# A change to a kernel

A Trainium2 kernel in raw Bass. Each change is traced through the code before it is run; then its result is given, and at the end why.

## The inputs

From the reference program:

~~~python
D_MODEL = 1024
BATCH = 1
SEQ = 512
DEPTH = 2
DEC_BATCH = 8
DEC_SEQ = 1
PAST_LEN = 2048
PAGE_SIZE = 128
N_A = DEPTH // 2
N_B = DEPTH - N_A
RWKV_HEAD = 64
RWKV_H = D_MODEL // RWKV_HEAD
DECAY_LORA = 64
AAA_LORA = 64
N_MIX = 6
GN_EPS = 64e-5
MLA_H = 8
QK_NOPE = 128
QK_ROPE = 64
V_HEAD = 128
Q_LORA = 384
KV_LORA = 256
ROPE_THETA = 10000.0
ATTN_SCALE = (QK_NOPE + QK_ROPE) ** -0.5
Q_BLOCK = 128
EPS = 1e-6
kernel_name = "yoco_rwkv7_mla_step"
_drawn_inputs = setup_inputs
def setup_inputs(seed: int = 0) -> dict:
    key = jax.random.key(seed)
    ks = iter(jax.random.split(key, 64))
    def nrm(shape, scale=1.0):
        return jax.random.normal(next(ks), shape, jnp.float32) * scale
    D = D_MODEL
    n_pages = PAST_LEN // PAGE_SIZE
    n_used = DEC_BATCH * n_pages
    n_phys = n_used + n_used // 4
    page_table = jax.random.permutation(next(ks), n_phys)[:n_used].reshape(DEC_BATCH, n_pages).astype(jnp.int32)
    H, K = RWKV_H, RWKV_HEAD
    return {
        "x_prompt": nrm((BATCH, SEQ, D)),
        "x_sample": nrm((DEC_BATCH, DEC_SEQ, D)),
        "c_prompt": nrm((BATCH, D)),
        "c_sample": nrm((DEC_BATCH, D)),
        "state_wkv": nrm((N_A, DEC_BATCH, H, K, K), 0.3),
        "state_shift": nrm((N_A, DEC_BATCH, D)),
        "cache_kv_latent": nrm((n_phys, PAGE_SIZE, KV_LORA)),
        "cache_k_rope": nrm((n_phys, PAGE_SIZE, QK_ROPE)),
        "page_table": page_table,
        "ada_w": nrm((DEPTH, D, 3 * D), 0.5 * D ** -0.5),
        "ada_b": nrm((DEPTH, 3 * D), 0.02),
        "norm_pre": 1.0 + nrm((DEPTH, D), 0.02),
        "norm_post": 1.0 + nrm((DEPTH, D), 0.02),
        "a_mu": jax.random.uniform(next(ks), (N_A, N_MIX, D), jnp.float32),
        "a_w_in": nrm((N_A, 4, D, D), D ** -0.5),
        "a_w0": -2.0 + nrm((N_A, D), 0.5),
        "a_w1": nrm((N_A, D, DECAY_LORA), D ** -0.5),
        "a_w2": nrm((N_A, DECAY_LORA, D), 0.5 * DECAY_LORA ** -0.5),
        "a_a0": nrm((N_A, D), 0.3),
        "a_a1": nrm((N_A, D, AAA_LORA), D ** -0.5),
        "a_a2": nrm((N_A, AAA_LORA, D), 0.5 * AAA_LORA ** -0.5),
        "a_k_k": 0.85 + nrm((N_A, D), 0.02),
        "a_k_a": 1.0 + nrm((N_A, D), 0.02),
        "a_r_k": nrm((N_A, H, K), 0.1),
        "a_gn_w": 1.0 + nrm((N_A, D), 0.02),
        "a_gn_b": nrm((N_A, D), 0.02),
        "a_w_out": nrm((N_A, D, D), D ** -0.5),
        "kv_ada_w": nrm((D, 2 * D), 0.5 * D ** -0.5),
        "kv_ada_b": nrm((2 * D,), 0.02),
        "kv_norm": 1.0 + nrm((D,), 0.02),
        "kv_w_a": nrm((D, KV_LORA + QK_ROPE), D ** -0.5),
        "kv_a_norm": 1.0 + nrm((KV_LORA,), 0.02),
        "kv_w_b": nrm((KV_LORA, MLA_H, QK_NOPE + V_HEAD), KV_LORA ** -0.5),
        "b_w_in": nrm((N_B, D, Q_LORA + MLA_H * V_HEAD), D ** -0.5),
        "b_q_norm": 1.0 + nrm((N_B, Q_LORA), 0.02),
        "b_w_q": nrm((N_B, Q_LORA, MLA_H, QK_NOPE + QK_ROPE), Q_LORA ** -0.5),
        "b_w_out": nrm((N_B, MLA_H * V_HEAD, D), (MLA_H * V_HEAD) ** -0.5),
    }
def setup_inputs(seed=0):
    import zlib
    import numpy as np
    out = dict(_drawn_inputs(seed))
    spreads = {}
    factors = {'norm_post': 4.63, 'a_gn_w': 6.062, 'a_gn_b': 6.429, 'kv_norm': 3.155, 'b_q_norm': 6.515}
    for name, (base, spread) in spreads.items():
        noise = np.random.default_rng([zlib.crc32(name.encode()), seed]).standard_normal(out[name].shape)
        drawn = base * np.exp(spread * noise) if base else spread * noise
        out[name] = __import__('jax').numpy.asarray(drawn.astype(out[name].dtype))
    for name, factor in factors.items():
        out[name] = (out[name] * factor).astype(out[name].dtype)
    return out
~~~

## The kernel

This version passes the check below. Parts that the changes do not touch are left out, as marked.

~~~python
from contextlib import ExitStack
import numpy as np
import concourse.bass as bass
from concourse import mybir
F32 = mybir.dt.float32
I32 = mybir.dt.int32
ALU = mybir.AluOpType
ACT = mybir.ActivationFunctionType
AX_X = mybir.AxisListType.X
P = 128
D = 1024
KT = D // P
T = 512
NS = 8
N = T + NS
HALF = N // 2
# ... lines 17 to 29 left out
ROPE = 64
# ... lines 31 to 39 left out
(V_PRE0, V_PRE1, V_POST0, V_POST1, V_MU, V_W0, V_A0, V_KK, V_KA, V_RK, V_GNW, V_GNB, V_KVN) = (
    0, 1, 2, 3, 4, 10, 11, 12, 13, 14, 15, 16, 17)
NVEC = 18
ADA_COLS = 512
ADA_GROUPS = 8 * D // ADA_COLS
ADA_MT = ADA_COLS // P
MOD_TILES = 8 * KT
M_SH0, M_SC0, M_G0, M_SH1, M_SC1, M_G1, M_SHK, M_SCK = (KT * i for i in range(8))
E05 = float(np.exp(np.float32(-0.5)))
ADA_FIRST = 4
ADA_PAIRS = PAIRS
# ... lines 51 to 56 stand in the diff
        def sb(name, shape, dt=F32):
            return ctx.enter_context(nc.sbuf_tensor(name, shape, dt))
        def sem(name):
            return ctx.enter_context(nc.semaphore(name))
        ring = sb("ring", [P, 3, 4096])
        R0 = sb("R0", [P, KT, N])
        R1 = sb("R1", [P, KT, N])
        R2 = sb("R2", [P, KT, N])
        XM = sb("XM", [P, 4, KT, N])
        vecs = sb("vecs", [P, NVEC, KT])
        ident = sb("ident", [P, P])
        ones = sb("ones", [P, P])
        cT = sb("cT", [P, KT, 1 + NS])
        adab = sb("adab", [P, MOD_TILES])
        mod = sb("mod", [P, MOD_TILES, 1 + NS])
        A0 = sb("A0", [P, KT, 1 + NS])
        decbuf = sb("decbuf", [P, 8, PAIRS, NS])
        arena = sb("arena", [P, ARENA])
# ... lines 75 to 83 left out
        cutX = cutter(ring[:, 2, :], 4096)
# ... lines 85 to 93 left out
        omka, nw0, na0 = cutA(KT), cutA(KT), cutA(KT)
        lhid = cutA(N)
        lora2 = cutA(2 * P).rearrange("p (s e) -> p s e", s=2)
        stat = arena[:, ARENA - N:ARENA]
        SAx = cutA(192)
        rhs = cutA(P)
        SS = [cutA(P) for _ in range(2)]
        Sout = rhs
        AR = [cutA(2 * T).rearrange("p (c a t) -> p c a t", c=NCH, a=2) for _ in range(2)]
        Vx = [cutA(TT * 192).rearrange("p (c x) -> p c x", c=TT) for _ in range(2)]
        BK = [cutA(2 * T).rearrange("p (a c j) -> p a c j", a=2, c=TT) for _ in range(2)]
# ... lines 105 to 111 stand in the diff
        cum, cumx = cut2(N), sg
        ecum, einv = cut0(N), cut2(N)
        kkT, sqk = cut2(N), cut2(N)
        tmb = sqk
# ... lines 116 to 122 stand in the diff
        shin = ring[:, 2, KT * P:KT * P + KT * NS].rearrange("p (k n) -> p k n", k=KT)
        shout = ring[:, 2, 1200:1200 + KT * (1 + NS)].rearrange("p (k n) -> p k n", k=KT)
        pj = ctx.enter_context(nc.psum_tensor("pj", [P, 2, 2, 512], F32))
        bk = ctx.enter_context(nc.psum_tensor("bk", [P, 4, 512], F32))
        pjs = [pj[:, s, :, 0:HALF] for s in range(2)]
        def two(ap):
            return ap.rearrange("p (a n) -> p a n", a=2)
        Sd = XM[:, 0, :, :].rearrange("p k n -> p (k n)")[:, 0:HD * HD].rearrange("p (i j) -> p i j", i=HD)
        Wd1 = XM[:, 1, :, :].rearrange("p k n -> p (k n)")[:, 0:HD * HD].rearrange("p (i j) -> p i j", i=HD)
        Wd2 = XM[:, 2, :, :].rearrange("p k n -> p (k n)")[:, 0:HD * HD].rearrange("p (i j) -> p i j", i=HD)
        Y = XM[:, 3, :, :]
# ... lines 134 to 146 left out
        shared = arena[:, 0:2 * N + 10 * ROPE + 4 * 384]
# ... lines 148 to 165 left out
        drow = shared[0:H, 0:PAST + 1]
        dval = shared[0:H, PAST + 4:PAST + 4 + KVL]
        dmx, dnm, dden, drc = (shared[0:H, PAST + 4 + KVL + i:PAST + 5 + KVL + i] for i in range(4))
        prT = cutB((NPAGES + 1) * H).rearrange("p (g h) -> p g h", g=NPAGES + 1)
        PN = rtmp[:, 0:T]
        PTb = st[:, 0:T].rearrange("p (b q) -> p b q", b=TT)
        ckr = kvg
        cutD = cutter(qa.rearrange("p a n -> p (a n)"), QT * N)
        dturn = cutD(6 * P).rearrange("p (q j) -> p q j", q=6)
        dq = cutD(6 * HD).rearrange("p (q j) -> p q j", q=6)
        sa = cutD(HD)
        yd = cutD(HD)
        wr, dot = cutD(HD), cutD(1)
# ... lines 179 to 185 stand in the diff
        CK = [x.rearrange("p (t c) -> p t c", t=NPAGES) for x in CKg]
        CR = [x.rearrange("p (t c) -> p t c", t=NPAGES) for x in CRg]
        qag = qa.rearrange("p a n -> p (a n)")
        KC = [x.rearrange("p (a k) -> p a k", a=2) for x in (ring[:, 2, 3072:4096], qag[:, 0:1024])]
        KR = [decbuf[:, :, :, :].rearrange("p a b c -> p (a b c)")[0:ROPE], qag[0:ROPE, 1024:1536]]
        WO = [ring[:, 0, :], R1g[:, 0:4096]]
# ... lines 192 to 203 stand in the diff
        s_adr, s_adt = sem("ada_rows_stored"), sem("ada_rows_turned")
        s_ada_mm = sem("ada_products_done")
        s_ada_out = sem("ada_tiles_stored")
        s_sq = sem("squares_ready")
        s_ss = sem("square_sums_done")
        s_ms = sem("mean_squares_ready")
        s_rstd = sem("rstd_ready")
        s_xm = sem("mixed_input_ready")
        s_l1 = sem("lora1_loaded")
        s_hid = sem("lora_hidden_products")
# ... lines 214 to 263 left out
        s_lt = sem("late_ada_rows_turned")
# ... lines 265 to 313 left out
        s_ckr = sem("decode_new_row_moved")
        s_do = sem("decode_output_done")
        s_y = sem("result_stored")
        LATE = ADA_FIRST + ADA_PAIRS
        stream = [("ada", LATE), ("w_out", 0), ("w_out", 1), ("ada", LATE + 1), ("ada", LATE + 2), ("ada", LATE + 3),
                  ("b_w_in", 0), ("b_w_in", 1), ("b_w_in", 2), ("kv_w_a", 0), ("w_q", 0), ("w_q", 1), ("uk", 0)]
        SI = {key: n for n, key in enumerate(stream)}
        NADA = ADA_GROUPS - LATE
        SPL = 4
        NQ_O, NQ_R, NQ_A = 0, KT + 1, 2 * KT + 1
# ... lines 324 to 330 stand in the diff
        def scored(n):
            return 5 * (n // TT) + n % TT + 1
        def used(n):
            name, g = stream[n]
            if name == "ada":
                return s_wu, g - LATE + 1
            return {"w_out": (s_om, KT) if g else (s_ow, 1), "kv_w_a": (s_kvm, 5), "b_w_in": (s_bm, QT + 4 * g),
                    "w_q": (s_bm, B_K if g else B_PE), "uk": (s_bm, B_L + 1)}[name]
        block = ctx.enter_context(nc.Block())
        def counter(eng, own):
            count = {}
            def mark(ins, s=None):
                s = own if s is None else s
                count[id(s)] = count.get(id(s), 0) + 1
                ins.then_inc(s, 1)
                return s, count[id(s)]
            def then(ins, s=None):
                eng.wait_ge(*mark(ins, s))
            return then, mark
        def store_state(sp, m):
            sp.wait_ge(s_Soa, m + 1)
            for h in range(2):
                sp.dma_start(o["wkv_p"][2 * m + h], Sout[h * HD:(h + 1) * HD, h * HD:(h + 1) * HD]).then_inc(s_Sst, 16)
# ... lines 354 to 360 stand in the diff
                    sp.dma_start(R0[:, :, :], d["xT"]).then_inc(s_x, 16)
                if g >= 2:
                    sp.wait_ge(s_ada_mm, g - 1)
                sp.dma_start(ring[:, g % 2, :], d["ada"][g]).then_inc(s_ada[g % 2], 16)
            def pair_weights(m):
                sp.dma_start(ring[:, m % 2, :], d["w_in"][m]).then_inc(s_pw[m % 2], 16)
                sp.dma_start(lora2[:, m % 2, :], d["lora2"][m]).then_inc(s_pw[m % 2], 16)
            def ada_group(j):
                sp.dma_start(ring[:, j % 2, :], d["ada"][ADA_FIRST + j]).then_inc(s_adl[j % 2], 16)
            def load(n):
                name, g = stream[n]
                src = d[name][g]
                sp.dma_start(ring[:, n % 3, 0:src.shape[1]], src).then_inc(s_w[n % 3], 16)
            for m in range(2):
                sp.wait_ge(s_ada_mm, ADA_FIRST - 1 + m)
                pair_weights(m)
            for m in range(PAIRS):
# ... lines 378 to 383 left out
                sp.wait_ge(s_ada_mm, ADA_FIRST + m + 1)
# ... lines 385 to 421 left out
        def _(act):
            then, mark = counter(act, s_act)
            A = nc.scalar.activation
            nc.scalar.preload_act_table_set("natural_log_exp_and_others")
            for name, dst in (("scanm", scanm), ("maskM", maskM), ("lowm", lowm), ("lv1", lv1), ("lvm", lvm),
                              ("id64", id64), ("bones", bones)):
                act.dma_start(dst, d[name]).then_inc(s_mask, 16)
            act.dma_start(lora1, d["lora1"]).then_inc(s_l1, 16)
            act.dma_start(shin, d["shiftT"]).then_inc(s_l1, 16)
            act.dma_start(ptab[:, :], d["page_table"]).then_inc(s_pt, 16)
            act.dma_start(prow[:, :], d["prow"]).then_inc(s_pt, 16)
            def first_ada_rows(g):
# ... lines 434 to 440 stand in the diff
            first_ada_rows(1)
            act.wait_ge(s_ms, 1)
            then(A(stat, stat, ACT.Ln))
            mark(A(stat, stat, ACT.Exp, scale=-0.5), s_rstd)
            first_ada_rows(2)
            first_ada_rows(3)
            act.wait_ge(s_a0, 1)
            for k in range(KT // 2, KT):
                last = A(R1[:, k, 0:T], R1[:, k, 0:T], ACT.Identity, scale=A0[:, k, 0:1], bias=mod[:, M_SH0 + k, 0:1])
                mark(last, s_ha)
# ... lines 451 to 457 left out
            mark(A(two(lhid)[LORA:P], pjs[1][LORA:P], ACT.Identity), s_hida)
            def prep(m, part):
                v = m % 2
                if part == "r":
# ... lines 462 to 467 left out
                    mark(A(two(rT), pjs[0], ACT.Identity), s_ra)
                if part == "k":
# ... lines 470 to 472 left out
                    mark(A(two(kT), pjs[1], ACT.Identity))
                    mark(A(two(sqk), pjs[1], ACT.Square, scale=vecs[:, V_KK, m:m + 1]), s_ra)
                if part == "v":
                    act.wait_ge(s_pjm, NUSE * m + U_V + 1)
                    mark(A(two(vT), pjs[0], ACT.Identity), s_ra)
# ... lines 478 to 500 left out
                if part == "tv":
                    act.wait_ge(s_pjm, NUSE * m + U_TV + 1)
                    act.wait_ge(s_zero, 1)
                    mark(A(Vx[v].rearrange("p c (h x) -> p c h x", x=HD)[:, :, 0:3:2, :],
                           pj[:, 0, 0, :].rearrange("p (c h x) -> p c h x", c=TT, h=2), ACT.Identity), s_ra)
                if part == "tb":
                    act.wait_ge(s_pjm, NUSE * m + U_TB + 1)
                    mark(A(BK[v].rearrange("p a c j -> p a (c j)"), pj[:, 1, :, :], ACT.Identity), s_ra)
            def scan(m, ch):
                pr = slice((ch % 2) * C, (ch % 2) * C + C)
                n = 4 * (NCH * m + ch)
                act.wait_ge(s_sc, n + 1)
                if ch == 0 and m >= 1:
                    act.wait_ge(s_Sst, 32 * m)
                mark(A(rhs[pr], bk[pr, 3, 0:P], ACT.Copy, scale=-1.0), s_sce)
                act.wait_ge(s_sc, n + 2)
                mark(A(SAx[pr].rearrange("p (h x) -> p h x", x=HD)[:, 0:3:2, :],
                       bk[pr, 0, 0:P].rearrange("p (h x) -> p h x", h=2), ACT.Identity), s_sce)
            def norm(m):
# ... lines 520 to 526 stand in the diff
                mark(A(ysq, yc, ACT.Square), s_gna)
                act.wait_ge(s_gnp, 2 * m + 2)
                then(A(ysq, bk[:, 1, :], ACT.Ln, scale=1.0 / HD, bias=GN_EPS))
                mark(A(ysq, ysq, ACT.Exp, scale=-0.5), s_gna)
            for part in ("r", "k", "wa", "v", "kk", "cum", "g", "tv", "tb"):
                prep(0, part)
            for m in range(PAIRS):
                more = m + 1 < PAIRS
                if more:
                    for part in ("r", "k", "wa", "v"):
                        prep(m + 1, part)
# ... lines 538 to 553 left out
            def ada_rows(i):
                act.wait_ge(s_wu, i + 1)
                mark(A(laterow, late_rows(i), ACT.Identity), s_lr)
            def ada_tiles(i):
                act.wait_ge(s_lt, i + 1)
                for t in range(ADA_MT):
                    n = ADA_MT * (LATE + i) + t
                    mark(A(mod[:, n, :], bk[:, 1, 9 * t:9 * t + 9], ACT.Identity, bias=adab[:, n:n + 1]), s_adb)
            act.wait_ge(s_dt, 1)
            mark(A(dturn[0:HD, 0:4, :], pj[0:HD, 0, 0, :].rearrange("p (q j) -> p q j", q=4), ACT.Identity))
            then(A(dturn[0:HD, 4:6, :], pj[0:HD, 0, 1, 0:256].rearrange("p (q j) -> p q j", q=2), ACT.Identity), s_dta)
            for hp in range(2):
                act.dma_start(dq[hp * HD:(hp + 1) * HD], dturn[0:HD, :, hp * HD:(hp + 1) * HD]).then_inc(s_dq, 16)
            def out_tile(layer, t):
                act.wait_ge(s_om, KT * layer + t + 1)
                if t < SPL:
                    ps, sq, y = pj[:, t % 2, 0, :], SQ[:, t, 0:T], Y[:, t, 0:T]
# ... lines 571 to 573 left out
                mark(A(y, ps, ACT.Identity), s_oa)
            def out_rows(layer):
                act.wait_ge(s_ow, layer + 1)
                mark(A(orow, bk[0:NS, 3, :], ACT.Identity), s_owa)
            def out_rows_turned(layer):
                act.wait_ge(s_odt, layer + 1)
                ps = bk[:, 3, 0:SPL * NS].rearrange("p (t s) -> p t s", t=SPL)
                mark(A(Y[:, 0:SPL, T:N], ps, ACT.Identity))
# ... lines 582 to 616 left out
            for k in range(KT // 2, KT):
                mark(A(H1[:, k, 0:T], HN[:, k, 0:T], ACT.Identity, scale=A0[:, k, 0:1], bias=mod[:, M_SH1 + k, 0:1]), s_hha)
            ada_rows(3)
            ada_tiles(3)
            for t in range(QT + KT):
                act.wait_ge(s_bm, t + 1)
                if t < QT:
                    mark(A(two(SQ[:, t, :]), pjs[t % 2], ACT.Square), s_nq)
                    mark(A(two(qa[:, t, :]), pjs[t % 2], ACT.Identity), s_ba)
# ... lines 626 to 633 left out
            for t in range(5):
# ... lines 635 to 641 left out
                mark(A(ckvT[:, :, t * P:t * P + n], bk[:, 2, 0:2 * n].rearrange("p (a n) -> p a n", a=2), ACT.Identity))
                mark(A(kpeT[:, t * P:t * P + n], bk[:, 2, 2 * n:3 * n], ACT.Identity), s_kvs)
# ... lines 644 to 646 left out
            for t in range(H):
                act.wait_ge(s_bm, B_Q + t + 1)
                mark(A(two(QN[:, t, :]), pjs[(B_Q + t) % 2], ACT.Identity), s_ba)
# ... lines 650 to 653 left out
            for t in range(H):
                act.wait_ge(s_bm, base + t + 1)
                mark(A(KN[:, t, :], pj[:, t % 2, 0, :], ACT.Identity), s_ba)
            for t in range(2 * TT):
                act.wait_ge(s_bm, base + H + t + 1)
                mark(A(VN[:, t // 2, (t % 2) * 512:(t % 2) * 512 + 512], bk[:, t % 2, :], ACT.Identity), s_ba)
            act.wait_ge(s_bm, base + H + 2 * TT + 1)
            mark(A(qlat, bk[:, 2, 0:2 * H * NS].rearrange("p (a h s) -> p a h s", a=2, h=H), ACT.Identity), s_ba)
# ... lines 662 to 666 left out
            def rows_turned(n):
# ... lines 668 to 670 left out
                mark(A(PTb[:, 0:n % TT + 1, :], bk[:, 1, 0:w].rearrange("p (b q) -> p b q", q=P), ACT.Identity), s_pa1)
            def cache_turned(n):
# ... lines 673 to 675 left out
                mark(A(KC[n % 2], pj[:, 0, :, :], ACT.Identity), s_kta)
# ... lines 677 to 679 left out
            def weights_turned(s):
                act.wait_ge(s_dpt, s + 1)
                act.wait_ge(s_dv, s)
                mark(A(prT[:, 0:NPAGES, :], bk[:, 3, 0:P].rearrange("p (g h) -> p g h", h=H), ACT.Identity))
                mark(A(prT[0:1, NPAGES, :], bk[0:1, 3, P:P + H], ACT.Identity), s_dpa)
# ... lines 685 to 696 left out
            out_tile(1, 0)
            weights_turned(NS - 1)
            for t in range(1, SPL):
                out_tile(1, t)
            out_rows(1)
            out_tile(1, SPL)
            out_rows_turned(1)
            for t in range(SPL + 1, KT):
                out_tile(1, t)
            rstd(st)
# ... lines 707 to 728 stand in the diff
                    pe.wait_ge(s_sq, 1)
                    for k in range(KT):
                        for a in range(2):
                            last = mm(pj[:, 0, a, 0:HALF], ones[:, :], R2[:, k, a * HALF:(a + 1) * HALF],
                                      start=(k == 0), stop=(k == KT - 1))
                    last.then_inc(s_ss, 1)
            first_ada_turn(ADA_FIRST - 1)
            pe.wait_ge(s_l1, 32)
            for e in range(2):
                pe.wait_ge(s_xm, e + 1)
                for k in range(KT):
                    for a in range(2):
                        last = mm(pj[e * LORA:(e + 1) * LORA, e, a, 0:HALF], lora1[:, k, e * LORA:(e + 1) * LORA],
                                  XM[:, e, k, a * HALF:(a + 1) * HALF], start=(k == 0), stop=(k == KT - 1))
                last.then_inc(s_hid, 1)
            def project(m, e, k0=0, k1=KT):
                s = e % 2
                if k0 == 0:
# ... lines 747 to 765 left out
                w = ring[:, m % 2, :].rearrange("p (e k c) -> p e k c", e=4, k=KT)
                for k in range(k0, k1):
                    for a in range(2):
                        last = mm(pj[:, s, a, 0:HALF], w[:, e, k, :], XM[:, e, k, a * HALF:(a + 1) * HALF],
                                  start=(k == 0), stop=(k == KT - 1))
                if k1 == KT:
                    last.then_inc(s_pjm, 1)
            def lora(m, e):
# ... lines 774 to 778 left out
                for a in range(2):
                    last = mm(pj[:, e, a, 0:HALF], lora2[r, m % 2, :], lhid[r, a * HALF:(a + 1) * HALF],
                              start=True, stop=True)
                last.then_inc(s_pjm, 1)
            def head_sums(m, which):
# ... lines 784 to 789 left out
                for a in range(2):
                    last = mm(pj[:, which, a, 0:HALF], bones, x[:, a * HALF:(a + 1) * HALF], start=True, stop=True)
                last.then_inc(s_pjm, 1)
            def turn_v(m):
                pe.wait_ge(s_rd, 3 * m + 1)
                for t in range(TT):
                    last = tr(pj[:, 0, 0, t * P:(t + 1) * P], vT[:, t * P:(t + 1) * P], ident[:, :])
                last.then_inc(s_pjm, 1)
            def turn_bk(m):
                pe.wait_ge(s_pd, 5 * m + 5)
                pe.wait_ge(s_rd, 3 * m + 3)
                for a, x in ((0, cum), (1, sqk)):
                    for t in range(TT):
                        last = tr(pj[:, 1, a, t * P:(t + 1) * P], x[:, t * P:(t + 1) * P], ident[:, :])
                last.then_inc(s_pjm, 1)
            def chunk_products(m, half):
                v = m % 2
                if half == 1:
# ... lines 808 to 811 left out
                elif m >= 1:
                    pe.wait_ge(s_gna, 3 * m)
                for h in range(2):
                    r = slice(h * HD, (h + 1) * HD)
                    for u in range(4):
                        t, cp = 2 * half + u // 2, u % 2
                        ch = 2 * t + cp
                        for a, x in ((0, Bt), (1, Kt_)):
                            c0 = (u // 2) * 256 + a * P
                            last = mm(bk[cp * C:(cp + 1) * C, 2 * half + h, c0:c0 + P], x[r, ch * C:(ch + 1) * C],
# ... lines 822 to 834 left out
                for b in range(BLK):
                    for cp in range(2):
                        r = slice(cp * C, (cp + 1) * C)
                        last = mm(bk[r, out, b * C:(b + 1) * C], lhsT[r, b, :], rhs_[r, b, :], start=True, stop=True)
                return last
            def level_z(m, l):
                pe.wait_ge(s_Te, (NLEV + 1) * m + l + 1)
                blocks(0, Mab, Tt).then_inc(s_Z, 1)
            def level_t(m, l):
                pe.wait_ge(s_Ze, NLEV * m + l + 1)
# ... lines 845 to 871 stand in the diff
                pr = slice(cp * C, (cp + 1) * C)
                n = NCH * m + ch
                both = lambda x: x.rearrange("p (h x) -> p h x", x=HD)[:, 0:3:2, :]
                pe.wait_ge(s_Se, n + m + 1)
                if ch == 0:
                    pe.wait_ge(s_Te, (NLEV + 1) * (m + 1))
                mm(bk[pr, 3, 0:P], AR[v][:, ch, 0, :], SS[ch % 2], start=True, stop=False)
                for h in range(2):
                    last = mm(bk[pr, 3, h * HD:(h + 1) * HD], MM[pr, h * TT + t, 2, :],
                              Vx[v][pr, t, h * P:h * P + HD], start=False, stop=(h == 1))
# ... lines 882 to 898 left out
                last.then_inc(s_sc, 1)
            def norm(m):
                pe.wait_ge(s_gna, 3 * m + 1)
                mm(bk[:, 0, :], bones, yc, start=True, stop=True).then_inc(s_gnp, 1)
                ada_turn(m)
                pe.wait_ge(s_Se, (NCH + 1) * (m + 1))
                tr(bk[:, 3, 0:P], SS[0], ident[:, :]).then_inc(s_So, 1)
                if m + 1 < PAIRS:
                    chunk_products(m + 1, 1)
                pe.wait_ge(s_gna, 3 * m + 2)
# ... lines 909 to 924 stand in the diff
            project(0, 1)
            lora(0, 0)
            lora(0, 1)
            project(0, 2)
            head_sums(0, 0)
            project(0, 3)
            turn_v(0)
            head_sums(0, 1)
            chunk_products(0, 1)
            turn_bk(0)
            for m in range(PAIRS):
# ... lines 936 to 942 left out
                for l in range(NLEV):
                    level_z(m, l)
                    if more:
                        if l == 0:
                            project(m + 1, 1, 0, KT // 2)
                        if l == 1:
                            project(m + 1, 1, KT // 2, KT)
                            lora(m + 1, 0)
                        if l == 2:
                            lora(m + 1, 1)
                            project(m + 1, 2, 0, KT // 2)
                        if l == 3:
# ... lines 955 to 962 stand in the diff
                    if more and ch == 0:
                        head_sums(m + 1, 0)
                    if more and ch == 4:
                        turn_v(m + 1)
                    if more and ch == 5:
                        head_sums(m + 1, 1)
                norm(m)
                if more:
                    turn_bk(m + 1)
            pe.wait_ge(s_yT, PAIRS)
            pe.wait_ge(s_Soa, PAIRS)
            pe.wait_ge(s_pp, 3 * PAIRS)
            for q in range(6):
                last = tr(pj[0:HD, 0, q // 4, (q % 4) * P:(q % 4 + 1) * P], decbuf[:, q, :, :].rearrange("p m s -> p (m s)"),
                          ident[:, :])
# ... lines 978 to 990 stand in the diff
                return mm(bk[:, 3, 0:NS], ones[:, :], src[:, k, T:N], start=(k == 0), stop=last)
            def out_weights(layer, g):
                if layer == 0:
                    n = SI[("w_out", g)]
                    arrived(n)
                    w = ring[:, n % 3, :]
                else:
                    w = WO[g]
                    pe.wait_ge(s_bw[g], 16)
                return w.rearrange("p (k e) -> p k e", k=KT)
            def out_tile(layer, t, src):
# ... lines 1002 to 1004 left out
                elif layer == 0 and t == 1:
                    pe.wait_ge(s_lr, 1)
                if t < SPL:
                    for k in range(KT):
                        last = mm(pj[:, t % 2, 0, :], w[:, k, :], src[:, k, 0:T], start=(k == 0), stop=(k == KT - 1))
                else:
                    for k in range(KT):
                        for a in range(2):
                            last = mm(pj[:, t % 2, a, 0:HALF], w[:, k, :], src[:, k, a * HALF:(a + 1) * HALF],
# ... lines 1014 to 1020 left out
            def turn_out_rows(layer):
                pe.wait_ge(s_owa, layer + 1)
                for t in range(SPL):
                    last = tr(bk[:, 3, t * NS:(t + 1) * NS], orow[:, t * P:(t + 1) * P], ident[0:NS, 0:NS])
# ... lines 1025 to 1038 left out
            tr(pj[:, 1, 1, 0:HD], ydt[0:HD, :], ident[0:HD, 0:HD]).then_inc(s_ydt, 1)
# ... lines 1040 to 1060 left out
            for t in range(QT + KT):
# ... lines 1062 to 1066 left out
                w = ring[:, n % 3, 0:KT * wid].rearrange("p (k e) -> p k e", k=KT)
# ... lines 1068 to 1071 left out
                for k in range(KT):
                    for a in range(2):
                        last = mm(pj[:, t % 2, a, 0:HALF], w[:, k, e * P:(e + 1) * P], H1[:, k, a * HALF:(a + 1) * HALF],
# ... lines 1075 to 1084 left out
            kw = ring[:, n % 3, 0:KT * 384].rearrange("p (k e) -> p k e", k=KT)
            pe.wait_ge(s_hh, 3)
            def kv_turn(t):
# ... lines 1088 to 1091 left out
                for a in range(3):
                    last = tr(bk[:, 2, a * c:(a + 1) * c], kvn[0:c, t, a * P:(a + 1) * P], ident[0:c, 0:c])
# ... lines 1094 to 1106 left out
            for u in range(16):
                n = SI[("w_q", u // 8)]
                arrived(n)
                w = ring[:, n % 3, 0:QT * D].rearrange("p (k e) -> p k e", k=QT)
# ... lines 1111 to 1113 left out
                elif u < 8:
                    pe.wait_ge(s_ba, B_Q + u - 1)
                elif u < 12:
# ... lines 1117 to 1122 left out
                for k in range(QT):
                    for a in range(2):
                        last = mm(out[:, a, :], w[:, k, e * P:(e + 1) * P], qa[:, k, a * HALF:(a + 1) * HALF],
# ... lines 1126 to 1129 left out
            uk = ring[:, n % 3, 0:2048].rearrange("p (a e) -> p a e", a=2)
            ukT = ring[:, n % 3, 2048:4096].rearrange("p (h c) -> p h c", h=H)
            pe.wait_ge(s_bd, KT + 3)
            for h in range(H):
                if h >= 2:
                    pe.wait_ge(s_ba, B_PE + h - 1)
                for a in range(2):
                    last = mm(pj[:, h % 2, 0, :], uk[:, a, h * P:(h + 1) * P], ckvT[:, a, 0:T], start=(a == 0), stop=(a == 1))
# ... lines 1138 to 1161 left out
            def turn_rows(n):
                pe.wait_ge(s_sd2, n + 1)
                pe.wait_ge(s_pa1, n)
                for b in range(n % TT + 1):
                    last = tr(bk[:, 1, b * P:(b + 1) * P], PN[:, b * P:(b + 1) * P], ident[:, :])
# ... lines 1167 to 1175 left out
            def turn_cache(n):
# ... lines 1177 to 1182 left out
                for k in range(4):
                    ks = slice(k * P, (k + 1) * P)
                    for a in range(2):
                        tr(pj[:, 0, a, ks], CK[v][:, 4 * g + k, a * P:(a + 1) * P], ident[:, :])
                    last = tr(pj[0:ROPE, 1, 0, ks], CR[v][:, 4 * g + k, :], ident[:, :])
                last.then_inc(s_kt, 1)
            def cache_scores(n):
# ... lines 1190 to 1193 left out
                out = pj[0:H, 1, 1, :]
# ... lines 1195 to 1204 left out
            def turn_weights(s):
                pe.wait_ge(s_dsa, s + 1)
                pe.wait_ge(s_dvd, s)
                for g in range(NPAGES):
                    tr(bk[:, 3, g * H:(g + 1) * H], drow[:, g * P:(g + 1) * P], ident[0:H, 0:H])
                tr(bk[0:1, 3, P:P + H], drow[:, PAST:PAST + 1], ident[0:H, 0:H]).then_inc(s_dpt, 1)
# ... lines 1211 to 1218 left out
            def turn_values(s):
# ... lines 1220 to 1222 left out
                for a in range(2):
                    last = tr(bk[:, 3, a * H:(a + 1) * H], dval[:, a * P:(a + 1) * P], ident[0:H, 0:H])
# ... lines 1225 to 1259 left out
                              start=(a == 0), stop=(a == 1))
            last.then_inc(s_do, 1)
            pe.wait_ge(s_pog, H + 1)
            out_rows(1, OG)
            out_tile(1, SPL, OG)
            turn_out_rows(1)
            for t in range(SPL + 1, KT):
                out_tile(1, t, OG)
            finish_sums(1)
        @block.gpsimd
# ... lines 1270 to 1276 stand in the diff
            then(G.memset(SAx[:, HD:2 * HD], 0.0), s_zero)
            then(G.memset(Vx[0][:, :, HD:2 * HD], 0.0), s_zero)
            then(G.memset(Vx[1][:, :, HD:2 * HD], 0.0), s_zero)
            pool.wait_ge(s_r2, 1)
            for k in range(KT):
                then(G.tensor_scalar(XM[:, 3, k, :], R2[:, k, :], vecs[:, V_MU + 3, k:k + 1], None, ALU.mult))
                last = G.tensor_tensor(XM[:, 3, k, :], XM[:, 3, k, :], R1[:, k, :], ALU.add)
                if k < KT - 1:
                    mark(last)
            then(last, s_xmp)
            for m in range(PAIRS):
                v = m % 2
                col = lambda n: vecs[:, n, m:m + 1]
# ... lines 1290 to 1328 left out
            for s_ in range(3):
                gather_keys(s_)
            pool.wait_ge(s_bm, B_L + 1)
            gather_latents(2)
            for s_ in range(3, NS):
                pool.wait_ge(s_dv, s_ - 2)
                gather_latents(s_)
                gather_keys(s_)
            add_squares(1)
        @block.vector
# ... lines 1339 to 1345 stand in the diff
                                     bk[:, 2 + g % 2, 0:36].rearrange("p (t n) -> p t n", n=9),
                                     adab[:, ADA_MT * g:ADA_MT * (g + 1)].unsqueeze(2).to_broadcast([P, ADA_MT, 9]),
                                     ALU.add), s_ada_out)
            ada(0)
            dve.wait_ge(s_ss, 1)
            then(V.tensor_scalar(two(stat), pjs[0], 1.0 / D, EPS, ALU.mult, ALU.add), s_ms)
            dve.wait_ge(s_rstd, 1)
            dve.wait_ge(s_x, 16)
            then(V.tensor_tensor(R1[:, :, :], R0[:, :, :], stat.unsqueeze(1).to_broadcast([P, KT, N]), ALU.mult))
            for g in range(1, ADA_FIRST):
# ... lines 1356 to 1358 left out
            then(V.tensor_tensor(A0[:, :, :], A0[:, :, :],
                                 vecs[:, V_PRE0, :].unsqueeze(2).to_broadcast([P, KT, 9]), ALU.mult), s_a0)
# ... lines 1361 to 1371 left out
            for n, (e, dst) in enumerate(((4, 0), (5, 1), (2, 2), (0, 0), (1, 1))):
                if n >= 3:
                    dve.wait_ge(s_hid, n - 2)
                for k in range(KT):
                    last = V.scalar_tensor_tensor(XM[:, dst, k, :], R2[:, k, :], vecs[:, V_MU + e, k:k + 1],
# ... lines 1377 to 1384 left out
            def prep(m, part):
                v = m % 2
                col = lambda n: vecs[:, n, m:m + 1]
# ... lines 1388 to 1423 left out
            def masks(m, half):
                if m == 0:
                    dve.wait_ge(s_store, 16)
                for h in range(2):
                    n = 2 * half + h
                    dve.wait_ge(s_M, 5 * m + 2 * (1 - half) + h + 1)
                    b0 = h * TT + 2 * half
# ... lines 1431 to 1433 left out
            def level_one(m):
                dve.wait_ge(s_M, 5 * m + 5)
                then(V.tensor_tensor(Mab.rearrange("p (h b) t -> p h b t", h=2),
# ... lines 1437 to 1439 left out
                for x, dst, a in ((MM[:, :, 0, :], Tt, 1), (Mab, Tm, 0)):
# ... lines 1441 to 1465 left out
            def ada_between(j):
                g = ADA_FIRST + j
                dve.wait_ge(s_adt, ADA_FIRST + j + 1)
                mark(V.tensor_tensor(mod[:, ADA_MT * g:ADA_MT * (g + 1), :],
                                     pj[:, 0, 1, 0:36].rearrange("p (t n) -> p t n", n=9),
                                     adab[:, ADA_MT * g:ADA_MT * (g + 1)].unsqueeze(2).to_broadcast([P, ADA_MT, 9]),
                                     ALU.add), s_ada_out)
            def norm(m):
# ... lines 1474 to 1483 left out
                then(V.tensor_scalar(yc, yc, vecs[:, V_GNW, m:m + 1], vecs[:, V_GNB, m:m + 1], ALU.mult, ALU.add))
# ... lines 1485 to 1532 left out
            then(V.tensor_tensor(r1d, pj[:, 1, 1, 0:HD].rearrange("p (m s) -> p m s", m=PAIRS), bc(vecs[:, V_GNW, :]), ALU.mult))
            then(V.tensor_tensor(r1d, r1d, bc(vecs[:, V_GNB, :]), ALU.add))
# ... lines 1535 to 1549 left out
            def residual(layer, gate, post):
                n = mean(D)
                then(V.tensor_tensor(A0[:, :, :], mod[:, gate:gate + KT, :], b9(vecs[:, post, :]), ALU.mult))
# ... lines 1553 to 1564 left out
            def scales(a, sc, g):
                then(V.tensor_scalar(a[:, :, :], mod[:, sc:sc + KT, :], 1.0, None, ALU.add))
                then(V.tensor_tensor(a[:, :, :], a[:, :, :], b9(vecs[:, g, :]), ALU.mult))
# ... lines 1568 to 1578 left out
            dve.wait_ge(s_adb, ADA_MT * NADA)
# ... lines 1580 to 1623 left out
            def cache_turned(n):
# ... lines 1625 to 1627 left out
                mark(V.tensor_copy(KR[n % 2], pj[0:ROPE, 1, 0, :]), s_ktd)
            def scores_stored(n):
# ... lines 1630 to 1633 left out
                mark(V.tensor_copy(drow[:, g * 512:(g + 1) * 512], pj[0:H, 1, 1, :]), s_dse)
# ... lines 1635 to 1678 left out
def host_layout(i):
# ... lines 1680 to 1692 left out
    r["cT"] = np.ascontiguousarray(c.T.reshape(KT, P, 1 + NS).transpose(1, 0, 2))
# ... lines 1694 to 1696 left out
    r["adab"] = np.ascontiguousarray(np.concatenate([i["ada_b"][0], i["ada_b"][1], i["kv_ada_b"]]).reshape(MOD_TILES, P).T)
# ... lines 1698 to 1700 left out
    r["vecs"] = np.ascontiguousarray(np.stack([v.reshape(KT, P).T for v in vs], 1))
# ... lines 1702 to 1728 left out
    r["qng"] = np.ascontiguousarray(i["b_q_norm"][0].reshape(QT, P).T)
    r["page_table"] = np.ascontiguousarray(np.repeat(i["page_table"].T, PAGE // 16, axis=0))
    r["cache_c"] = i["cache_kv_latent"].reshape(-1, NPAGES * KVL)
    r["cache_r"] = i["cache_k_rope"].reshape(-1, NPAGES * ROPE)
    inv = f(ROPE_THETA) ** (-np.arange(ROPE // 2, dtype=f) / f(ROPE // 2))
    pos = np.concatenate([np.arange(T), np.full(NS, PAST)]).astype(f)
    ang = pos[:, None] * inv[None, :]
    cs = np.concatenate([np.cos(ang), np.cos(ang)], 1).astype(f)
    sn = np.concatenate([-np.sin(ang), np.sin(ang)], 1).astype(f)
    r["cosT"], r["sinT"] = (np.concatenate([a.T, a.T], 0).copy() for a in (cs, sn))
    r["cosN"], r["sinN"] = (np.ascontiguousarray(np.concatenate([a, np.zeros((5 * P - N, ROPE), f)], 0)
# ... lines 1740 to 1745 stand in the diff
    r["maskM"] = np.concatenate([t > s, t >= s, t > s, t >= s], 1).astype(f)
    r["lowm"] = (t < s).astype(f)
    off = lambda a, b, m: (a // (2 * m) == b // (2 * m)) & (a % (2 * m) >= m) & (b % (2 * m) < m)
    r["lv1"] = np.stack([off(s, t, 1), off(t, s, 1)], 1).astype(f)
    r["lvm"] = np.stack([off(t, s, m) for m in LEVELS], 1).astype(f)
    r["id64"] = (s == t).astype(f)
    hb = np.arange(P) // HD
    r["bones"] = (hb[:, None] == hb[None, :]).astype(f)
    r["scanm"] = np.broadcast_to(np.where(np.arange(N) < T, np.arange(N) % C != 0, False).astype(f), (P, N)).copy()
    return r
OUTS = {"shift": (P, KT, 1 + NS), "wkv_p": (2 * PAIRS, HD, HD), "wkv_s": (P, HD, HD), "ckv": (N, KVL),
# ... lines 1757 to 1773 left out
~~~

## The check

Each version is built for the chip and then run in the instruction-level simulator with its race detector on. The run must end, and the outputs must be finite and agree with the reference within bounds. A version can fail by a data race, a semaphore race, a deadlock, NaN or inf, wrong values, a read of memory that it has not written, or a refusal by the build. The simulator fills memory that was never written with NaN and refuses most reads of bytes that still belong to an earlier tile.

## Change 1, to the kernel above

~~~diff
--- before.py
+++ after.py
@@ -51,6 +51,7 @@
 U_R, U_K, U_W, U_A, U_V, U_SS, U_G, U_TV, U_BO, U_TB = range(10)
 NUSE = 10
 ARENA = 9580
+G32 = 32
 def build(nc, d, o):
     ctx = ExitStack()
     with ctx:
@@ -105,7 +106,7 @@
         pc = cutA(2 * NCH).rearrange("p (s c) -> p s c", s=2)
         MM = cutX(BLK * 256).rearrange("p (b q t) -> p b q t", b=BLK, q=4)
         Mab, Tm, Tt, Zt = (cutX(BLK * C).rearrange("p (b t) -> p b t", b=BLK) for _ in range(4))
-        adarow = Mab.rearrange("p b t -> p (b t)")[0:9]
+        adarow = Mab.rearrange("p b t -> p (b t)")
         rT, kT, vT, bT, kmT = (cut0(N) for _ in range(5))
         wa = cut0(2 * N).rearrange("p (a n) -> p a n", a=2)
         sg, aT = wa[:, 0, :], wa[:, 1, :]
@@ -116,7 +117,7 @@
         gT = [cut2(N) for _ in range(2)]
         bon = [cut2(N) for _ in range(2)]
         Bt, Kt_ = cutA(T), cutA(T)
-        arow = [ring[0:9, 2, 2048 + 512 * i:2560 + 512 * i] for i in range(2)]
+        arow = [ring[:, 2, 2048 + 512 * i:2560 + 512 * i] for i in range(2)]
         yc = Zt.rearrange("p b t -> p (b t)")
         ysq = Tm.rearrange("p b t -> p (b t)")
         lora1 = ring[:, 2, 0:KT * P].rearrange("p (k e) -> p k e", k=KT)
@@ -179,7 +180,7 @@
         bst, bag, rsd = cutD(6), cutD(2), cutD(1)
         ydt = cutD(P)
         orow = shared[0:NS, 1680:1680 + 512]
-        laterow = shared[0:9, 2192:2192 + 512]
+        laterow = shared[:, 2192:2192 + 512]
         R1g = R1[:, :, :].rearrange("p a b -> p (a b)")
         CKg = [R1g[:, 0:4096], ring[:, 1, :], ring[:, 0, :]]
         CRg = [ring[:, 2, i * 1024:(i + 1) * 1024] for i in range(3)]
@@ -192,12 +193,14 @@
         ptab = sb("ptab", [P, NS], I32)
         pidx = sb("pidx", [P, NS], I32)
         prow = sb("prow", [P, 1])
+        sel = sb("sel", [P, 9])
         s_const = sem("constants_loaded")
         s_mask = sem("masks_loaded")
         s_x = sem("x_loaded")
         s_ada = [sem("ada_group_loaded0"), sem("ada_group_loaded1")]
         s_adl = [sem("ada_group_between_pairs0"), sem("ada_group_between_pairs1")]
         s_a0 = sem("input_scale_ready")
+        s_bz = sem("ada_banks_cleared")
         s_ha = sem("input_tiles_by_act")
         s_r2 = sem("shift_difference_ready")
         s_xmp = sem("mixed_input_by_pool")
@@ -324,7 +327,7 @@
         NQ_O1 = NQ_A + QT
         B_Q, B_PE, B_K, B_V, B_L = 11, 19, 27, 35, 43
         def late_rows(i):
-            return pj[0:9, 1, 0, :] if i == 0 else bk[0:9, 0, :]
+            return pj[:, 1, 0, :] if i == 0 else bk[:, 0, :]
         def rope_slot(u):
             return pjs[u % 2] if (u - 8) // 2 % 2 == 0 else bk[:, 2 * (u % 2):2 * (u % 2) + 2, 0:HALF]
         NSTEP = TT * H
@@ -354,7 +357,8 @@
         @block.sync
         def _(sp):
             for name, dst in (("cT", cT[:, :, :]), ("ident", ident[:, :]), ("ones", ones[:, :]),
-                              ("vecs", vecs[:, :, :]), ("adab", adab[:, :])):
+                              ("vecs", vecs[:, :, :]), ("adab", adab[:, :]),
+                              ("sel", sel[:, :])):
                 sp.dma_start(dst, d[name]).then_inc(s_const, 16)
             for g in range(ADA_FIRST):
                 if g == 1:
@@ -434,7 +438,7 @@
                 act.wait_ge(s_ada_mm, g + 1)
                 if g >= 2:
                     act.wait_ge(s_adt, g - 1)
-                mark(A(arow[g % 2], bk[0:9, g % 2, :], ACT.Identity), s_adr)
+                mark(A(arow[g % 2], bk[:, g % 2, :], ACT.Identity), s_adr)
             first_ada_rows(0)
             act.wait_ge(s_x, 16)
             mark(A(R2[:, :, :], R0[:, :, :], ACT.Square), s_sq)
@@ -520,7 +524,7 @@
                 act.wait_ge(s_sc, 4 * NCH * (m + 1))
                 mark(A(yc, bk[:, 2, :], ACT.Identity), s_gna)
                 act.wait_ge(s_ada_mm, ADA_FIRST + m + 1)
-                mark(A(adarow, pj[0:9, 0, 1, :], ACT.Identity), s_adr)
+                mark(A(adarow, pj[:, 0, 1, :], ACT.Identity), s_adr)
                 act.wait_ge(s_So, m + 1)
                 mark(A(Sout, bk[:, 3, 0:P], ACT.Identity), s_Soa)
                 act.wait_ge(s_gnd, m + 1)
@@ -707,22 +711,30 @@
         @block.tensor
         def _(pe):
             mm, tr = nc.tensor.matmul, nc.tensor.transpose
-            pe.wait_ge(s_const, 80)
+            pe.wait_ge(s_const, 96)
+            def ada_half(out, w, i):
+                for j in range(4):
+                    k = 4 * i + j
+                    last = mm(out[j * G32:j * G32 + 9, :], cT[:, k, :], w[:, k, :], start=(i == 0), stop=(i == 1))
+                return last
+            def ada_columns(out, rows_):
+                for t in range(ADA_MT):
+                    last = mm(out[:, 9 * t:9 * t + 9], rows_[:, t * P:(t + 1) * P], sel[:, :], start=True, stop=True)
+                return last
             def first_ada_turn(g):
                 pe.wait_ge(s_adr, g + 1)
                 if g >= 2:
                     pe.wait_ge(s_ada_out, g - 1)
-                for t in range(ADA_MT):
-                    last = tr(bk[:, 2 + g % 2, 9 * t:9 * t + 9], arow[g % 2][:, t * P:(t + 1) * P], ident[0:9, 0:9])
-                last.then_inc(s_adt, 1)
+                ada_columns(bk[:, 2 + g % 2, :], arow[g % 2]).then_inc(s_adt, 1)
             for g in range(ADA_FIRST):
                 pe.wait_ge(s_ada[g % 2], 16 * (g // 2 + 1))
                 if g >= 2:
                     pe.wait_ge(s_adr, g - 1)
                 w = ring[:, g % 2, :].rearrange("p (k e) -> p k e", k=KT)
-                for k in range(KT):
-                    last = mm(bk[0:9, g % 2, :], cT[:, k, :], w[:, k, :], start=(k == 0), stop=(k == KT - 1))
-                last.then_inc(s_ada_mm, 1)
+                if g < 2:
+                    pe.wait_ge(s_bz, 2)
+                ada_half(bk[:, g % 2, :], w, 0)
+                ada_half(bk[:, g % 2, :], w, 1).then_inc(s_ada_mm, 1)
                 if g >= 1:
                     first_ada_turn(g - 1)
                 if g == 1:
@@ -845,27 +857,24 @@
                 blocks(2, Tm, Zt).then_inc(s_T, 1)
                 if l < NLEV - 1:
                     blocks(1, Zt, Tm).then_inc(s_T, 1)
-            def ada_slice(m, k):
-                if k == 0:
+            def ada_slice(m, i):
+                if i == 0:
                     pe.wait_ge(s_adl[m % 2], 16 * (m // 2 + 1))
                     pe.wait_ge(s_rd, 3 * m + 4 if m + 1 < PAIRS else 3 * m + 3)
                     pe.wait_ge(s_ada_out, ADA_FIRST + m)
                 w = ring[:, m % 2, :].rearrange("p (k e) -> p k e", k=KT)
-                last = mm(pj[0:9, 0, 1, :], cT[:, k, :], w[:, k, :], start=(k == 0), stop=(k == KT - 1))
-                if k == KT - 1:
+                last = ada_half(pj[:, 0, 1, :], w, i)
+                if i == 1:
                     last.then_inc(s_ada_mm, 1)
             def fill(m, ch, gap):
                 if ch < 3 and m + 1 < PAIRS:
                     k = 2 + 2 * ch + gap
                     project(m + 1, 3, k, k + 1)
-                k = 2 * (ch - 3) + gap if ch < 6 else ch
-                if ch >= 3 and (ch < 6 or gap == 0):
-                    ada_slice(m, k)
+                if ch in (3, 4) and gap == 0:
+                    ada_slice(m, ch - 3)
             def ada_turn(m):
                 pe.wait_ge(s_adr, ADA_FIRST + m + 1)
-                for t in range(ADA_MT):
-                    last = tr(pj[:, 0, 1, 9 * t:9 * t + 9], adarow[:, t * P:(t + 1) * P], ident[0:9, 0:9])
-                last.then_inc(s_adt, 1)
+                ada_columns(pj[:, 0, 1, :], adarow).then_inc(s_adt, 1)
             def scan(m, ch):
                 v = m % 2
                 t, cp = ch // 2, ch % 2
@@ -909,16 +918,16 @@
                 mm(bk[:, 1, :], bones, ysq, start=True, stop=True).then_inc(s_gnp, 1)
             def arrived(n):
                 pe.wait_ge(s_w[n % 3], 16 * (n // 3 + 1))
-            def late_ada(i, k0, k1):
+            def late_ada(i, i0, i1):
                 n = SI[("ada", LATE + i)]
-                if k0 == 0:
+                if i0 == 0:
                     arrived(n)
                     if i == 0:
                         pe.wait_ge(s_ra, 7 * PAIRS)
                 w = ring[:, n % 3, :].rearrange("p (k e) -> p k e", k=KT)
-                for k in range(k0, k1):
-                    last = mm(late_rows(i), cT[:, k, :], w[:, k, :], start=(k == 0), stop=(k == KT - 1))
-                if k1 == KT:
+                for half in range(i0, i1):
+                    last = ada_half(late_rows(i), w, half)
+                if i1 == 2:
                     last.then_inc(s_wu, 1)
             pe.wait_ge(s_mask, 112)
             project(0, 0)
@@ -955,8 +964,8 @@
                             project(m + 1, 2, KT // 2, KT)
                         if l == 4:
                             project(m + 1, 3, 0, 2)
-                    elif l >= 1:
-                        late_ada(0, 2 * (l - 1), 2 * l)
+                    elif l in (1, 2):
+                        late_ada(0, l - 1, l)
                     level_t(m, l)
                 for ch in range(NCH):
                     scan(m, ch)
@@ -978,13 +987,11 @@
             last.then_inc(s_dt, 1)
             def ada(i):
                 pe.wait_ge(s_lr, i)
-                late_ada(i, 0, KT)
+                late_ada(i, 0, 2)
             def ada_turn(i):
                 pe.wait_ge(s_lr, i + 1)
                 pe.wait_ge(s_adb, ADA_MT * i)
-                for t in range(ADA_MT):
-                    last = tr(bk[:, 1, 9 * t:9 * t + 9], laterow[:, t * P:(t + 1) * P], ident[0:9, 0:9])
-                last.then_inc(s_lt, 1)
+                ada_columns(bk[:, 1, :], laterow).then_inc(s_lt, 1)
             def prompt_sum(src, k, last):
                 return mm(bk[:, 2, :], ones[:, :], src[:, k, 0:T], start=(k == 0), stop=last)
             def decode_sum(src, k, last):
@@ -1270,7 +1277,7 @@
         def _(pool):
             then, mark = counter(pool, s_pool)
             G = nc.gpsimd
-            pool.wait_ge(s_const, 80)
+            pool.wait_ge(s_const, 96)
             then(G.tensor_scalar(nw0, vecs[:, V_W0, :], -1.0, None, ALU.mult), s_zp)
             then(G.tensor_scalar(na0, vecs[:, V_A0, :], -1.0, None, ALU.mult), s_zp)
             then(G.tensor_scalar(omka, vecs[:, V_KA, :], -1.0, 1.0, ALU.mult, ALU.add), s_zp)
@@ -1339,7 +1346,9 @@
         def _(dve):
             then, mark = counter(dve, s_dve)
             V = nc.vector
-            dve.wait_ge(s_const, 80)
+            dve.wait_ge(s_const, 96)
+            then(V.memset(pj[:, :, :, HALF:512], 0.0), s_bz)
+            then(V.memset(bk[:, 0:2, :], 0.0), s_bz)
             def ada(g):
                 dve.wait_ge(s_adt, g + 1)
                 mark(V.tensor_tensor(mod[:, ADA_MT * g:ADA_MT * (g + 1), :],
@@ -1740,6 +1749,7 @@
                             .reshape(5, P, ROPE).transpose(1, 0, 2)) for a in (cs, sn))
     r["causal"] = np.where(np.arange(P)[None, :] <= np.arange(P)[:, None], 0, NEG).astype(f)
     r["prow"] = (np.arange(P) % 8).astype(f)[:, None]
+    r["sel"] = (np.arange(P)[:, None] % G32 == np.arange(9)[None, :]).astype(f)
     r["ident"] = np.eye(P, dtype=f)
     r["ones"] = np.ones((P, P), f)
     s, t = np.meshgrid(np.arange(P) % C, np.arange(C), indexing="ij")
~~~

### Trace

1. The hunks in order.
 - `G32 = 32` is added.
 - `adarow` (Mab), `arow` (ring slot 2, columns 2048 to 3071) and `laterow` (arena columns 2192 to 2703) grow from 9 to 128 partitions.
 - A new SBUF tensor `sel` [P, 9] and a semaphore `s_bz` are added.
 - `late_rows` returns all partitions of `pj[:, 1, 0, :]` or `bk[:, 0, :]`.
 - The sync engine loads `sel`, so `s_const` reaches 96.
 - ACT's copies of ada rows read all partitions.
 - The PE gets `ada_half` and `ada_columns`, a wait on `s_bz`, and two-step versions of `ada_slice` and `late_ada`. `fill` and the level loop are re-timed.
 - Pool and DVE wait for 96.
 - DVE clears `pj[:, :, :, HALF:512]` and `bk[:, 0:2, :]`.
 - The host adds `sel`.

2. Arithmetic of `ada_half`. For i=0 and j=0..3, k is 0..3. For i=1, k is 4..7. Quadrant j therefore gathers k=j and k=j+4 in rows 32j to 32j+8. All eight K tiles are covered once. `ada_columns` computes `rows_[:, tP:(t+1)P].T @ sel`, where `sel[p, n]` is 1 when p % 32 == n. Column n is the sum of rows n, 32+n, 64+n and 96+n, which is the full product already transposed. Output is [128, 9] at columns 9t, with 36 used for t=0..3. This matches what DVE and ACT read.

3. Are the outputs legal? The stationary operand is [128, 9], the moving one [128, 512], and the output is 512 fp32, one bank. Output starts are 0, 32, 64 and 96. The Trainium skill's TensorE page names these four as the column tile starts, so row 96 with 9 rows is allowed there. The PSUM page lets different column tiles write one bank on disjoint partitions; only different row tiles may not. All contractions start at partition 0, so there is one row tile.

4. Accumulation bits. Does `start=(i == 0)` on j=1 wipe j=0's partial sum? The PSUM page makes the zero region bank × the quadrants written, and each j sits in its own quadrant. So four starts in one bank are independent. The later i=1 adds where its own quadrant's bits are set.

5. Can another start hit the same bank between i=0 and i=1? In `first_ada` the two halves are adjacent. Between pairs, i=0 is issued at ch 3 gap 0 and i=1 at ch 4 gap 0. `turn_v(m+1)` follows scan 4 and writes `pj[:, 0, 0]`; `head_sums(m+1, 0)`, which writes `pj[:, 0, 1]`, comes at ch 0; `head_sums(m+1, 1)` uses `pj[:, 1]` at ch 5. Scan products go to `bk`. In the last pair `late_ada(0, 0, 1)` is at l=1 and `(0, 1, 2)` at l=2; between them come `level_t` and `level_z` in `bk`, while the sum lies in `pj[:, 1, 0]`. The partial sums survive.

6. Rows 9 to 31 of each quadrant are read by ACT but not written by these matmuls. Who wrote them? For `bk[:, 0:2, :]` DVE's memset did. For `pj[:, 0, 1, :]`, columns 0 to 259 come from full-partition products and columns 260 to 511 from the memset, since HALF = 520/2 = 260. For `pj[:, 1, 0, :]`, `turn_bk` writes four 128-column blocks over all partitions. For `bk[:, 0, :]` in the late groups, `mm(bk[:, 0, :], bones, yc, ...)` fills it. All are finite values, and `sel` multiplies them by zero, so neither NaN nor a wrong sum follows.

7. Order of the memsets. `then(V.memset(...), s_bz)` gives 1 and then 2, DVE waiting on each. The PE runs `pe.wait_ge(s_bz, 2)` before its first matmul at g=0. Its first use of `pj` is the square sums at g=1, later on the same queue. ACT's first PSUM read follows `s_ada_mm` 1. No PSUM access can meet the memsets, and VectorE fp32 writes to PSUM are legal.

8. `s_const`: six loads give 6 × 16 = 96, and PE, Pool and DVE all wait for the full count. `sel` is read only by the PE, after 96. A wait on this semaphore in left-out ACT lines cannot be seen.

9. Space: ring 49152, R0 to R2 49920, XM 66560, vecs 576, ident and ones 1024, cT 288, adab 256, mod 2304, A0 288, decbuf 2048, arena 38320, ptab, pidx and prow 68, sel 36. The sum is 210840 bytes against about 208 KiB (224 KiB less 16 KiB). About 2 KiB remain before padding; lines 75 to 83 are left out, but the growth is 36 bytes.

10. `arow` on 128 partitions covers Mab and Tm, columns 2048 to 3071. `lora1` ends at 1024, `shin` at 1088 and `shout` at 1272, so no live neighbour is hit. `level_one(0)` waits `s_M` 5, which the PE signals after `first_ada_turn(3)` in its program order, and MATMULs complete in order.

11. `adarow` now also covers partitions 64 to 127 of Mab, read by `blocks(0, Mab, Tt)` with cp=1. ACT's write comes after `s_sc` reaches 4·NCH·(m+1), and the PE issues every `level_z(m, ...)` before that scan. The next writer, `level_one(m+1)`, waits `s_M` 5(m+1)+5; the `chunk_products(m+1, 1)` that contributes follows `ada_turn(m)` on the PE. Closed.

12. `laterow` widened is the least visible place. Which arena tiles does it now hit on partitions 9 to 127? With the masks cut first, SAx, `rhs`/`Sout` and SS[0] would fall near these columns; lines 85 to 93 are left out, so offsets are not certain. PE reads of such tiles end by the `s_sc` and `s_So` waits in ACT's last `norm`. `Sout` is read by two store DMAs, one on partitions 0 to 63 and one on 64 to 127. On this layout the old 9-row `laterow` already met the first store. An `s_Sst` wait that orders it must count both stores, since the DMA page gives meaning only to the full count. That wait would be in left-out lines (538 to 553 or the sync engine's).

13. Neighbours of `laterow` later: `orow` ends at column 2192, where `laterow` begins. `drow` and `dval` belong to the attention phase, after ACT's `ada_tiles(3)`. Turn i+1 is guarded by `s_adb` and `s_lt` as before: `ada_rows(i+1)` follows `ada_tiles(i)`, which waited `s_lt` i+1.

14. Earlier increments. `s_ada_mm` for pair m now fires at ch 4, not ch 7. It releases loads into `ring[:, m % 2]`, whose only remaining reader was this ada group, and `lora2[m % 2]`, read long before. ACT waits `s_sc` before it. `s_wu` 1 fires at l=2, releasing slot 0 only after its last matmul. The sync order in lines 385 to 421 is left out, but slot contents are finished at the signal.

15. New quadrants and bank conflicts. `ada_slice` still waits `s_rd` 3m+4 and `s_ada_out`, covering full-partition readers of `pj[:, 0, 1]`. `late_ada(1)` writes `bk[:, 0]` after `s_lr` 1, which follows ACT's last `norm`; that norm's `s_gnd` wait follows DVE's work on the means. `out_tile` t=1 waits `s_lr` 1 before `pj[:, 1, 0]`. No unordered pair shows.

16. No fault is found. The riskiest new access is ACT's read of PSUM rows that no ada matmul writes, closed by `then(V.memset(pj[:, :, :, HALF:512], 0.0), s_bz)`, its `bk` twin and the PE's wait for 2. The remaining doubt is the unseen arena ordering around `laterow`. The forecast is a pass.

Verdict before the run: it passes the check (chance of passing: 82 in 100).

### Result

The version passed the check. It also gave the right result on a Trainium2 chip.

## Why change 1 passed

A near version read memory that it had not written, or went out of bounds:

~~~text
RuntimeError: Attempt to read data for psum tensor pj (id: 1) accessed memory that's partially uninitialized
~~~

From that version to this one:

~~~diff
--- before.py
+++ after.py
@@ -733,5 +733,5 @@
                 w = ring[:, g % 2, :].rearrange("p (k e) -> p k e", k=KT)
                 if g < 2:
-                    pe.wait_ge(s_bz, 1)
+                    pe.wait_ge(s_bz, 2)
                 ada_half(bk[:, g % 2, :], w, 0)
                 ada_half(bk[:, g % 2, :], w, 1).then_inc(s_ada_mm, 1)
@@ -1348,4 +1348,5 @@
             V = nc.vector
             dve.wait_ge(s_const, 96)
+            then(V.memset(pj[:, :, :, HALF:512], 0.0), s_bz)
             then(V.memset(bk[:, 0:2, :], 0.0), s_bz)
             def ada(g):
~~~

The weak place is ACT's `mark(A(adarow, pj[:, 0, 1, :], ACT.Identity), s_adr)`, which now reads 128 partitions. `ada_half` writes only rows 0 to 8, 32 to 40, 64 to 72 and 96 to 104 of that bank. On the other rows, full-partition products reach columns 0 to 259, because HALF is 260. In the printed code nothing else fills columns 260 to 511 of `pj[:, 0, 1]` there before that copy: `turn_bk` fills `pj[:, 1]`, and `turn_v` fills `pj[:, 0, 0]`.

`then(V.memset(pj[:, :, :, HALF:512], 0.0), s_bz)` fills them, and `pe.wait_ge(s_bz, 2)` puts both memsets ahead of the first ada product. The near version has only the `bk` memset and waits for 1. Its message names `pj` as partially uninitialized; likely the read is that ACT copy, though the message names no instruction.

The rule comes from the check's list of failures and from the message: unwritten PSUM may as a rule not be read. Multiplying by the zeros in `sel` afterwards does not excuse the read.

The four starts in one bank are also safe. The Trainium skill's PSUM page limits what a start clears to the bank and the quadrants written, and each `j * G32` start has its own quadrant.

The trace in hindsight. Step 6 decided it, with step 7 for the order; step 16 named the same memset as the line that closes the riskiest read. The recount agrees: 210840 bytes in the printed tensors with about 2,000 to spare, `s_const` 96, and the pair's last ada product moved from ch 7 to ch 4.

Step 12 rested on left-out lines: the arena offsets of SAx, `rhs` and SS, and its remark that the old `laterow` "already met the first store", are not printed. Steps 13 and 14 lean partly on unseen ACT and sync lines. The simulator run shows no race at the widened `laterow`, so that doubt is settled for the check; the chip run shows a right result there, not the ordering.

To carry over. When a PSUM read is widened from the rows that products write to all 128 partitions, find for each bank and column range who wrote the remaining rows first. Zero weights applied later do not replace that write.
